# A change to a kernel

A Trainium2 kernel in raw Bass. Each change is traced through the code before it is run; then its result is given, and at the end why.

## The inputs

From the reference program:

~~~python
D_MODEL = 1024
BATCH = 1
SEQ = 256
DEPTH = 2
CHUNK = 64
Q_BLOCK = 128
PLE_DIM = 256
MLA_HEADS = 4
MLA_NOPE = 64
MLA_ROPE = 32
MLA_V = 64
MLA_Q_RANK = 192
MLA_KV_RANK = 128
ROPE_THETA = 10000.0
DIFF_HEADS = 4
DIFF_QK = 64
DIFF_V = 2 * DIFF_QK
SB_HEADS = 4
SB_D = 64
REL_BUCKETS = 32
REL_MAX_DIST = 128
N_EXPERTS = 16
N_GROUPS = 4
EXPERTS_PER_GROUP = N_EXPERTS // N_GROUPS
TOP_K = 2
D_EXPERT = 512
MLA_IN = MLA_Q_RANK + MLA_KV_RANK + MLA_ROPE
DIFF_IN = 2 * DIFF_HEADS * 2 * DIFF_QK + DIFF_HEADS * DIFF_V
SB_IN = 3 * SB_HEADS * SB_D
D_IN = MLA_IN + DIFF_IN + SB_IN
D_MIX = MLA_HEADS * MLA_V + DIFF_HEADS * DIFF_V + SB_HEADS * SB_D
DEEPNORM_ALPHA = (2 * DEPTH) ** 0.25
DEEPNORM_BETA = (8 * DEPTH) ** -0.25
EPS = 1e-5
NEG_INF = -1e30
GLA_HEADS = 4
GLA_DK = 128
GLA_DV = 128
GLA_QK = GLA_HEADS * GLA_DK
GLA_V = GLA_HEADS * GLA_DV
GLA_GATE_RANK = 16
GLA_GATE_NORM = 16.0
GLA_CHUNK = 64
GMLP_GROUPS = 4
GMLP_GROUP_CH = 128
GMLP_CHUNK = 128
MOBA_HEADS = 4
def setup_inputs(seed=0):
    out = dict(first_inputs(seed))
    for name, value in second_inputs(seed + 1).items():
        if name != "x":
            out[name + "_2"] = value
    return out
def setup_inputs(seed=0):
    import zlib
    import numpy as np
    out = dict(_drawn_inputs(seed))
    spreads = {}
    factors = {'mla_q_norm': 8.0,
     'mla_kv_norm': 4.767,
     'w_gate_up_2': 2.763,
     'b_gate_2': 7.772,
     'gla_norm_w_2': 27.333,
     'gmlp_ln_g_2': 51.629,
     'gmlp_ln_b_2': 48.596,
     'gmlp_b_s_2': 2.992}
    for name, (base, spread) in spreads.items():
        noise = np.random.default_rng([zlib.crc32(name.encode()), seed]).standard_normal(out[name].shape)
        drawn = base * np.exp(spread * noise) if base else spread * noise
        out[name] = __import__('jax').numpy.asarray(drawn.astype(out[name].dtype))
    for name, factor in factors.items():
        out[name] = (out[name] * factor).astype(out[name].dtype)
    return out
~~~

## The kernel

This version passes the check below. Parts that the changes do not touch are left out, as marked.

~~~python
from contextlib import ExitStack
import numpy as np
import concourse.mybir as mybir
F32 = mybir.dt.float32
F32R = mybir.dt.float32r
I32 = mybir.dt.int32
ALU = mybir.AluOpType
ACT = mybir.ActivationFunctionType
AX = mybir.AxisListType
P = 128
SLOTS = P // 2
GROUP = 4
# ... lines 13 to 169 left out
class Signals:
# ... lines 171 to 184 left out
    def landing(self, name, *label):
        return self.mark(name, *label, by=16)
    def also(self, name, *label):
        self.value[name, label] = self.count[name]
    def at(self, name, *label):
        return self.sem(name), self.value[name, label] if self.counted else 1
    def now(self, name):
        return self.sem(name), self.count.get(name, 0)
class Banks:
# ... lines 194 to 196 left out
    def restart(self):
        self.turn, self.former = 0, [()] * 8
    def hold(self, pe, label, banks, by):
        for sig, old in sorted({f for b in banks for f in self.former[b]}):
# ... lines 201 to 205 left out
    def take(self, pe, label, by, n=1, among=8):
        b = self.turn % among
        if b + n > among:
            b = 0
        self.turn = b + n
        return self.hold(pe, label, list(range(b, b + n)), by)
    def pairs(self):
        b = (self.turn + self.turn % 2) % 8
        self.turn = b + 4
        return b, (b + 2) % 8
    def wait_free(self, pe, bank):
        for sig, label in sorted({f for f in self.former[bank] if f}):
# ... lines 218 to 229 left out
def build(nc, a, out):
    with ExitStack() as ctx:
        def sb(name, shape, dt=F32):
# ... lines 233 to 236 left out
        sig = Signals(lambda name: ctx.enter_context(nc.semaphore(name)))
        banks = Banks(sig)
# ... lines 239 to 274 left out
        before = const[:, C_SBKEEP:C_SBKEEP + P]
# ... lines 276 to 374 left out
        def load_unit(sp, u):
# ... lines 376 to 387 left out
            sp.dma_start(u.whole, plan[u.u][1]).then_inc(*sig.landing(f"raw{u.raw}_loaded", u.u))
        def load_half(sp, u, half):
            ks = slice(4 * half, 4 * half + 4)
            sp.dma_start(u.whole[:, ks, :], plan[u.u][1][:, ks, :]).then_inc(*sig.landing(f"unit{u.u}_half{half}_loaded", u.u))
# ... lines 392 to 445 left out
        def project_T(pe, names, x, by, KC=KD, among=8, between=None, norm=None):
# ... lines 447 to 477 left out
        def project_T_wide(pe, names, x, by, KC=KD, among=8):
# ... lines 479 to 489 left out
        def project_rows(pe, label, names, n, x, by, among=8, at=None, between=None, norm=None, halfway=None):
# ... lines 491 to 495 left out
            for name in names:
# ... lines 497 to 499 left out
                if norm:
                    keep_clock(pe, banks.turn % among, 4)
# ... lines 502 to 548 left out
        def project_tiles(pe, names, x, by, among=8, norm=None):
            for name in names:
# ... lines 551 to 554 left out
                if norm:
                    keep_clock(pe, banks.turn % among, 4)
# ... lines 557 to 575 left out
        def rows_to_T(pe, label, first=0):
            for t in range(NT):
                keep_clock(pe, banks.turn % 4, 8 if t else first)
                turn_tile(pe, label, t)
        def turn_probs(pe, label, source, pairs, ok):
            pe.wait_ge(*ok)
            for i, b in enumerate(pairs):
                banks.hold(pe, f"{label} turn{i}", (b, b + 1), "dve_took" if i else "act_took")
# ... lines 584 to 586 left out
                last.then_inc(*sig.mark("ps", f"{label} turn{i}"))
# ... lines 588 to 595 left out
        def scores(pe, label, t, kq, at=None):
# ... lines 597 to 609 left out
        def rows_takes(e, feed, label, names, who, put, between=None):
# ... lines 611 to 742 left out
            dve.tensor_scalar(st[:, 0:4], st[:, 0:4], scale, None, ALU.mult).then_inc(*sig.mark(chain, f"{label} max"))
        def softmax_scalar(act, label, t, scale, st, dst, chain):
            view = score_view(banks.of(label), t)
            act.wait_ge(*sig.at(chain, f"{label} max"))
            for hd in range(4):
                last = act.activation(dst[:, hd, :], view[:, hd, :], ACT.Exp, bias=st[:, hd:hd + 1], scale=scale,
                                      accum_out=st[:, 4 + hd:5 + hd])
            last.then_inc(*sig.mark("act_took", label))
        def softmax_scale(dve, label, st, dst, n, chain):
            dve.wait_ge(*sig.at("act_took", label))
            dve.reciprocal(st[:, 8:12], st[:, 4:8]).then_inc(*sig.mark(chain))
            dve.wait_ge(*sig.now(chain))
            dve.tensor_tensor(dst, dst, bcast_last(st[:, 8:12], n), ALU.mult).then_inc(*sig.mark(chain, f"{label} probs"))
        def turn_takes(e, label, b, i, dst, put):
            e.wait_ge(*sig.at("ps", f"{label} turn{i}"))
            return put(dst[:, 2 * i:2 * i + 2, :], PS[:, b:b + 2, 0:384])
        def step(e, chain, ins, *label):
            ins.then_inc(*sig.mark(chain, *label))
            e.wait_ge(*sig.now(chain))
        pos_i = mem(3072, 2 * S).bitcast(I32).rearrange("p (a s) -> p a s", a=2)
        posk = mem(3072 + S, S)
        lam_in = mem(3584, 512).rearrange("p (j l n) -> p j l n", l=DEPTH, j=4)
        rw = mem(13312, KD * 16).rearrange("p (k e) -> p k e", k=KD)
        x_raw = mem(11264, KD * S).rearrange("p (k s) -> p k s", k=KD)
        posf = mem(4608, 512).rearrange("p (a s) -> p a s", a=2)
        ang, turns, red = mem(2048, 256), mem(2304, 256), (mem(2560, 256), mem(2816, 256))
        posq = small[:, 184:248].rearrange("p (t q) -> p t q", t=NT)
        past = tuple(v[:, c:c + 768].rearrange("p (q k) -> p q k", q=2) for v, c in (
            (opb_whole[0], 0), (opb_whole[1], 0), (opa_whole[0], 0), (opa_whole[0], 1024), (opa_whole[1], 0), (opa_whole[1], 1024),
            (arena, 11264), (arena, 12032)))
        bias_by_head = nc.dram_tensor("bias_by_head", (P, 4, 768), F32, kind="Internal").ap()
        def bias_landing(g):
            return (bias8.rearrange("p h k -> p (h k)") if g < 2 else mem(9216, 1536))[:, 768 * (g % 2):768 * (g % 2) + 768]
        TWO_PI = 6.283185307179586
        PI1 = 6.28125
        PI2 = float(np.float32(TWO_PI - PI1) - np.float32(np.float32(TWO_PI - PI1) % np.float32(2.0 ** -20)))
        PI3 = TWO_PI - PI1 - PI2
        MAGIC = 12582912.0
        def positions_sync(sp):
            for i, name in enumerate(("positions", "positions_2")):
                sp.dma_start(pos_i[:, i, :], a[name].rearrange("a s -> (a s)").partition_broadcast(P)).then_inc(
                    *sig.landing("positions_in", "all"))
        def tables_sync(sp):
            sp.dma_start(relb[:, :, :], a["bias_rows"]).then_inc(*sig.landing("tables_in"))
            sp.dma_start(const[:, C_COL:N_CONST], a["consts"][:, C_COL:N_CONST]).then_inc(*sig.landing("tables_in", "all"))
        def consts_sync(sp):
            sp.dma_start(const[:, 0:C_COL], a["consts"][:, 0:C_COL]).then_inc(*sig.landing("consts_in", "all"))
        def lambda_sync(sp):
            for j, n in enumerate(("q1", "k1", "q2", "k2")):
                sp.dma_start(lam_in[:, j, :, :].rearrange("p l n -> p (l n)"),
                             a["diff_lambda_" + n].rearrange("l n -> (l n)").partition_broadcast(P)).then_inc(
                    *sig.landing("small_in", "lambda"))
        def small_sync(sp):
            for dst, src in ((b1cols[:, :, 0], a["mla_q_norm"][:, 0:P]), (b1cols[0:64, :, 1], a["mla_q_norm"][:, P:Q_RANK]),
                             (b1cols[:, :, 2], a["mla_kv_norm"]), (b1cols[:, :, 3], a["diff_subln"]),
                             (b2cols[:, :, 4], a["gla_norm_w_2"])):
                sp.dma_start(dst, src.rearrange("l p -> p l")).then_inc(*sig.landing("small_in"))
            for l in range(DEPTH):
                sp.dma_start(b2cols[:, l, 0:4], a["b_gate_2"][l].rearrange("(c p) -> p c", p=P)).then_inc(
                    *sig.landing("small_in"))
            sp.dma_start(rb_row[:, :], a["router_b"].partition_broadcast(P)).then_inc(*sig.landing("small_in"))
            sp.dma_start(rw[:, :, :], a["router_w"].rearrange("(k p) e -> p k e", p=P)).then_inc(*sig.landing("small_in"))
            sp.dma_start(h[:, :, :], a["x"][0].rearrange("(t p) d -> p t d", p=P)).then_inc(*sig.landing("small_in", "all"))
        def tables_scalar(act):
            for g in range(4):
                name = f"bias {g}"
                act.wait_ge(*sig.at("ps", name))
                step(act, "act_took", act.activation(bias_landing(g).rearrange("p (q k) -> p q k", q=2),
                                                     PS[:, banks.of(name):banks.of(name) + 2, 0:384], ACT.Copy), name)
                act.dma_start(bias_by_head[:, g, :], bias_landing(g)).then_inc(*sig.landing("bias_out", "all"))
                yield
            act.wait_ge(*sig.at("bias_out", "all"))
            for j in range(4):
                act.dma_start(bias8[32 * j:32 * j + 32, :, :], bias_by_head[32 * j:32 * j + 16, :, :].rearrange(
                    "(h c) g (q k) -> (c g q) h k", h=4, q=2)).then_inc(*sig.landing("bias_in", "all"))
            yield
            sines(act, 0, red, "tab_dve")
            yield
            for l in range(DEPTH):
                act.wait_ge(*sig.at("tab_dve", f"lambda sums {l}"))
                act.activation(lam[:, l, 0:2], lam[:, l, 0:2], ACT.Exp).then_inc(*sig.mark("tab_act", f"lambda {l}"))
        def reduced_angles(dve, blk, ang, turns, red):
            c = "tab_dve"
            for part in range(2):
                r = red[part]
                step(dve, c, dve.tensor_scalar(turns, ang, 1.0 / TWO_PI, 0.25 * (1 - part), ALU.mult, ALU.add))
                step(dve, c, dve.tensor_scalar(turns, turns, MAGIC, None, ALU.add))
                step(dve, c, dve.tensor_scalar(turns, turns, MAGIC, None, ALU.subtract))
                yield
                step(dve, c, dve.scalar_tensor_tensor(r, turns, -PI1, ang, ALU.mult, ALU.add))
                step(dve, c, dve.scalar_tensor_tensor(r, turns, -PI2, r, ALU.mult, ALU.add))
                step(dve, c, dve.scalar_tensor_tensor(r, turns, -PI3, r, ALU.mult, ALU.add))
                yield
                if part == 0:
                    step(dve, c, dve.tensor_scalar(r, r, TWO_PI / 4, None, ALU.add))
                dve.tensor_scalar(r, r, 3.1415925, -3.1415925, ALU.min, ALU.max).then_inc(
                    *sig.mark(c, f"angle {blk}{part}"))
                yield
        def sines(act, blk, red, by):
            for part in range(2):
                act.wait_ge(*sig.at(by, f"angle {blk}{part}"))
                act.activation(rope_tab[:, 2 * blk + part, :], red[part], ACT.Sin,
                               scale=col(COL_SIGN) if part else 1.0).then_inc(*sig.mark("tab_act", f"rope {blk}"))
        def tables_vector(dve):
            c = "tab_dve"
            dve.wait_ge(*sig.at("positions_in", "all"))
            step(dve, c, dve.tensor_copy(posf, pos_i[:, :, :]))
            dve.tensor_copy(posk, posf[:, 0, :]).then_inc(*sig.mark(c, "positions"))
            yield
            dve.wait_ge(*sig.at("tables_in", "all"))
            step(dve, c, dve.tensor_tensor(relb[:, 0, :], relb[:, 0, :], relb[:, 1, :], ALU.subtract))
            dve.tensor_scalar(relb[:, 0, :], relb[:, 0, :], 8.0, None, ALU.mult).then_inc(*sig.mark(c, "bias steps"))
            yield
            dve.wait_ge(*sig.at("tab_pool", "positions"))
            for i in range(16):
                if i >= N_PAST and i % 4 == 0:
                    dve.wait_ge(*sig.at("ps", f"bias {(i - N_PAST) // 4}"))
                for t, k0, n in ((0, 0, P), (1, P, S)):
                    dve.scalar_tensor_tensor(past[i % N_PAST][:, :, k0:k0 + n], bcast_mid(posk[:, 0:n], 2), col(COL_STEP),
                                             bcast_last(posq[:, t, 2 * i:2 * i + 2], n), ALU.subtract, ALU.is_ge).then_inc(
                        *sig.mark(c, f"past {i}"))
                yield
            dve.wait_ge(*sig.at("small_in", "lambda"))
            for l in range(DEPTH):
                products = lam_in[:, 0::2, l, :]
                step(dve, c, dve.tensor_tensor(products, products, lam_in[:, 1::2, l, :], ALU.mult))
                dve.tensor_reduce(lam[:, l, 0:2], products, AX.X, ALU.add).then_inc(*sig.mark(c, f"lambda sums {l}"))
            yield
            step(dve, c, dve.tensor_scalar(ang, posf[:, 0, :], col(COL_INV1), None, ALU.mult))
            step(dve, c, dve.tensor_scalar(rope_tab[:, 3, :], posf[:, 1, :], col(COL_INV1 + 1), None, ALU.mult))
            halves = reduced_angles(dve, 0, ang, turns, red)
            take_steps(halves, 3)
            yield
            take_steps(halves, 5)
            yield
            dve.wait_ge(*sig.at("bias_in", "all"))
            for k0 in (64, 320):
                dve.tensor_tensor(bias8[0:64, :, k0:k0 + 64], bias8[0:64, :, k0:k0 + 64], bcast_mid(chunk_mask, 4),
                                  ALU.add).then_inc(*sig.mark(c, "bias"))
            yield
            for l in range(DEPTH):
                dve.wait_ge(*sig.at("tab_act", f"lambda {l}"))
                step(dve, c, dve.tensor_tensor(lam[:, l, 2:3], lam[:, l, 0:1], lam[:, l, 1:2], ALU.subtract))
                lam_init = 0.8 - 0.6 * float(np.exp(-0.3 * l))
                dve.tensor_scalar(lam[:, l, 3:4], lam[:, l, 2:3], lam_init, None, ALU.add).then_inc(*sig.mark(c, "lambdas"))
        def tables_gpsimd(pool):
            pool.wait_ge(*sig.at("tab_dve", "positions"))
            pool.wait_ge(*sig.now("mla_pool"))
            for c in range(4):
                for t in range(NT):
                    rows = slice(32 * c, 32 * c + 32)
                    of_block = posk[rows, P * t:P * t + P].rearrange("p (j x) -> p j x", j=4)[:, :, 8 * c:8 * c + 8]
                    step(pool, "tab_pool", pool.tensor_copy(
                        posq[rows, t, :].rearrange("p (g j q) -> p g j q", g=4, j=4),
                        of_block.rearrange("p j (g q) -> p g j q", q=2)), "positions")
# ... lines 898 to 903 stand in the diff
                    for j in range(4):
                        last = pe.matmul(PS[32 * j:32 * j + 32, b + q, 0:384], relb.rearrange("p a n -> p (a n)"),
                                         past[(4 * g + j) % N_PAST][:, q, :], start=True, stop=True)
                last.then_inc(*sig.mark("ps", f"bias {g}"))
                yield
        T0, T2, T1, T3 = (mem(1536 * i, 1536).rearrange("p (h n) -> p h n", h=4) for i in range(4))
        dqT = mem(6144, 1024).rearrange("p (c s) -> p c s", c=4)
        dkT = mem(7168, 1024).rearrange("p (c s) -> p c s", c=4)
        dv = mem(8192, 1024).rearrange("p (t h d) -> p t h d", t=NT, h=4)
        sqkT = mem(9216, 1024).rearrange("p (c s) -> p c s", c=4)
        sv = mem(10240, 512).rearrange("p (t h d) -> p t h d", t=NT, h=4)
        T0f = T0.rearrange("p h n -> p (h n)")
        crow = T0f[:, 0:640].rearrange("p (t n) -> p t n", t=NT)
        cqT = T0f[:, 640:1152].rearrange("p (c s) -> p c s", c=2)
        ckvT = T0f[:, 1152:1408]
        qf = mem(10752, 1024).rearrange("p (h s) -> p h s", h=4)
        kf = mem(11776, 1024).rearrange("p (h s) -> p h s", h=4)
        mv = mem(12800, 512).rearrange("p (t h d) -> p t h d", t=NT, h=4)
        su_q = pslot[:, 0:1024].rearrange("p (k h n) -> p k h n", k=2, h=4)
        su_kv = pslot[:, 1024:1536].rearrange("p (h n) -> p h n", h=4)
        su_kn = pslot[:, 1536:1792].rearrange("p (h n) -> p h n", h=4)
        su_vn = pslot[:, 1792:2048].rearrange("p (h n) -> p h n", h=4)
        kraw, kr, kr2 = mem(12800, S)[0:32, :], mem(12800, S)[64:96, :], mem(13056, S)[64:96, :]
        latent_T = mem(13056, S)[0:64, :]
        qr, qr2 = dqT[64:96, :, :], dkT[64:96, :, :]
        z, sp_, ex = T0, T1, T2
        M1, MT = T3, T2
        A1, A2, AT = T1, T2, T3
        orow1 = mem(6144, 1024).rearrange("p (t h d) -> p t h d", t=NT, h=4)
        y_raw = [mem(7168 + 512 * t, 512).rearrange("p (h s) -> p h s", h=4) for t in range(NT)]
        keep = bcast_mid(const[:, C_SBKEEP:C_SBKEEP + P], 4)
        sneg = bcast_mid(const[:, C_SBNEG:C_SBNEG + P], 4)
        ms = small[:, 16:32]
        st_mla = [small[:, 112 + 12 * t:124 + 12 * t] for t in range(NT)]
        st_diff = [[small[:, 32 + 24 * m + 12 * t:44 + 24 * m + 12 * t] for t in range(NT)] for m in range(2)]
        so1 = small[:, 80:112]
        def sb_q(hd):
            return sqkT[64 * (hd % 2):64 * (hd % 2) + 64, hd // 2, :]
        def sb_k(hd):
            return sqkT[64 * (hd % 2):64 * (hd % 2) + 64, 2 + hd // 2, :]
        def half_rows(b, hd):
            return PS[64 * (hd % 2):64 * (hd % 2) + 64, b, (hd // 2) * S:(hd // 2 + 1) * S]
        def tensor_block1(pe, tables, l):
            L = lambda *names: tuple(f"{n} {l}" for n in names)
            n_ = lambda name: f"{name} {l}"
            if l == 0:
                pe.wait_ge(*sig.at("warm", "tile"))
                for _ in range(30):
                    pe.matmul(PS[:, 7, 0:P], bias8[:, 0, 0:P], bias8[:, 0, P:2 * P], start=True, stop=True)
                project_first_unit(pe, units[0])
            else:
                project_rows(pe, n_("mla 0"), L("mla 0"), 256, hT, "act_took", among=4, norm=f"ln2 {l - 1}")
                project_T(pe, L("diff q0"), hT, "act_took")
            project_T(pe, L("diff q1"), hT, "act_took")
            for name in ("diff k0", "diff k1"):
                project_T(pe, L(name), hT, "act_took")
                take_steps(tables, 1)
            if l == 0:
# ... lines 962 to 967 stand in the diff
                                     k == KD - 1, k == 0)
            last.then_inc(*sig.mark("ps", n_("mla 1")))
            sig.also("ps", n_("mla 1 r"))
            take_steps(tables, 1)
            if l == 0:
                pe.wait_ge(*sig.at("consts_in", "all"))
            pe.wait_ge(*sig.at("act_took", n_("mla 1 r")))
            b = banks.take(pe, n_("mla 1 c"), "act_took")
            for t in range(NT):
                last = transpose(pe, PS[:, b, t * 64:t * 64 + 64], latent_T[:, t * P:(t + 1) * P])
            last.then_inc(*sig.mark("ps", n_("mla 1 c")))
            banks.turn = 1
            project_T(pe, L("sb q"), hT, "act_took")
            for taken in ("diff q0", "diff q1", "diff k0", "diff k1"):
                pe.wait_ge(*sig.at("act_took", n_(taken)))
            for t in range(NT):
                n = seg(t)[1]
                both = [banks.hold(pe, n_(f"diff s{t}{m}"), ((2 + m,), (4 + 2 * m, 5 + 2 * m))[t], "act_took") for m in range(2)]
                for hd in range(4):
                    for m, b in enumerate(both):
                        r = slice(64 * m, 64 * m + 64)
                        last = pe.matmul(score_view(b, t)[:, hd, :], dqT[r, hd, t * P:(t + 1) * P], dkT[r, hd, 0:n], start=True,
                                         stop=True)
                        if hd == 3:
                            last.then_inc(*sig.mark("ps", n_(f"diff s{t}{m}")))
            banks.turn = 0
            project_T(pe, L("sb k"), hT, "act_took")
            for t in range(NT):
                pe.wait_ge(*sig.at("mla_dve", n_(f"rows {t}")))
                b = banks.take(pe, n_(f"crow T{t}"), "act_took")
                transpose(pe, PS[:, b, 0:P], crow[:, t, 0:P])
                transpose(pe, PS[0:64, b, P:2 * P], crow[:, t, P:Q_RANK])
                transpose(pe, PS[:, b, 2 * P:3 * P], crow[:, t, Q_RANK:]).then_inc(*sig.mark("ps", n_(f"crow T{t}")))
            project_rows(pe, n_("sb v"), L("sb v"), 256, hT, "act_took", at=(3, 0))
            pe.wait_ge(*sig.at("mla_pool", n_("up weights")))
            pe.wait_ge(*sig.at("act_took", n_("crow T1")))
            b = banks.hold(pe, n_("mla v"), (1,), "act_took")
            for t in range(NT):
                last = pe.matmul(PS[:, b, t * S:(t + 1) * S], ckvT[:, t * P:(t + 1) * P],
                                 su_vn.rearrange("p h n -> p (h n)"), start=True, stop=True)
            last.then_inc(*sig.mark("ps", n_("mla v")))
            b = banks.hold(pe, n_("mla k"), (2,), "act_took")
            for c in range(2):
                last = pe.matmul(PS[:, b, c * S:(c + 1) * S], su_kn[:, 2 * c:2 * c + 2, :].rearrange("p h n -> p (h n)"),
                                 ckvT, start=True, stop=True)
            last.then_inc(*sig.mark("ps", n_("mla k")))
            b = banks.hold(pe, n_("mla qv"), (4, 5), "act_took dve_took")
            for hd in range(4):
# ... lines 1016 to 1019 left out
            turn_probs(pe, n_("diff"), A1, (6, 2), sig.at("diff_dve", n_("probs 1")))
# ... lines 1021 to 1050 left out
            pe.wait_ge(*sig.at("mla_dve", n_("q rope")))
# ... lines 1052 to 1059 left out
            pe.wait_ge(*sig.at("diff_dve", n_("rows")))
# ... lines 1061 to 1067 left out
            pe.wait_ge(*sig.at("diff_dve", n_("y lo 0")))
            accumulate_rows(pe, L("w_o 1"), opa, 2, n_("ln1"), False, False,
                            midway=lambda: pe.wait_ge(*sig.at("diff_dve", n_("y lo 1"))))
            turn_probs(pe, n_("mla"), M1, (0, 2), sig.at("mla_dve", n_("mla s1") + " probs"))
# ... lines 1072 to 1083 left out
            banks.turn = 1
# ... lines 1085 to 1094 left out
        def scalar_block1(act, feed, tables, l):
# ... lines 1096 to 1110 left out
            project_takes(act, feed, L("diff q1"), "act_took", into(dqT[:, 2:4, :]))
# ... lines 1112 to 1139 left out
            if l == 0:
                act.wait_ge(*sig.at("small_in", "all"))
                act.wait_ge(*sig.at("consts_in", "all"))
# ... lines 1143 to 1145 left out
            def diff_exp(t, m):
                k0, n = seg(t)
                softmax_scalar(act, n_(f"diff s{t}{m}"), t, 0.125, st_diff[m][t], (A1, A2)[m][:, :, k0:k0 + n], "diff_dve")
# ... lines 1149 to 1196 left out
            def mla_exp(t):
                k0, n = seg(t)
                softmax_scalar(act, n_(f"mla s{t}"), t, float((64 + 32) ** -0.5), st_mla[t], M1[:, :, k0:k0 + n], "mla_dve")
# ... lines 1200 to 1223 left out
                    act.wait_ge(*sig.at("ps", name))
                    copy(ple[:, t, 512 * half:512 * half + 512], PS[:, banks.of(name), :]).then_inc(*sig.mark("act_took", name))
                if half == 0:
                    turned_hi(act, n_("ln1"), 0)
                    norm_squares(act, n_("ln1"), 1)
            turned_hi(act, n_("ln1"), 1)
            feed(n_("ple proj"))
        def vector_block1(dve, feed, tables, l):
            L = lambda *names: tuple(f"{n} {l}" for n in names)
            n_ = lambda name: f"{name} {l}"
            copy = dve.tensor_copy
            if l > 0:
                feed(n_("mla 0"))
            if l == 0:
                feed.split_until(2)
                take_steps(tables, 2)
            feed(n_("diff q0"))
            take_steps(tables, 4)
            feed(n_("diff q1"))
            take_steps(tables, 4)
            feed(n_("diff k0"))
            take_steps(tables, 4)
            feed(n_("diff k1"))
            take_steps(tables, 4)
            if l == 0:
                feed(n_("mla 0"))
            take_steps(tables, 1)
            feed(n_("mla 1"))
            take_steps(tables, 2)
            c = "mla_dve"
            def k_rope():
                dve.wait_ge(*sig.at("act_took", n_("mla 1 r")))
                if l == 0:
                    dve.wait_ge(*sig.at("tab_act", "rope 0"))
                dve.tensor_tensor(kr, kraw, cos1[0:32, :], ALU.mult).then_inc(*sig.mark(c))
                step(dve, c, dve.stream_shuffle(kr2, kraw, SWAP_HALVES))
                step(dve, c, dve.tensor_tensor(kr2, kr2, sin1[64:96, :], ALU.mult))
                dve.tensor_tensor(kf[64:96, :, :], bcast_mid(kr, 4), bcast_mid(kr2, 4), ALU.add).then_inc(
                    *sig.mark(c, n_("k rope")))
            if l > 0:
                k_rope()
            dve.wait_ge(*sig.at("junk_act", n_("mla squares")))
            ms4 = ms[:, 0:4].rearrange("p (t j) -> p t j", j=2)
            dve.tensor_scalar(ms4[:, :, 0], ms4[:, :, 0], 1.0 / Q_RANK, None, ALU.mult).then_inc(*sig.mark(c))
            step(dve, c, dve.tensor_scalar(ms4[:, :, 1], ms4[:, :, 1], 1.0 / KV_RANK, None, ALU.mult))
            dve.tensor_scalar(ms[:, 4:8], ms[:, 0:4], 1.0, EPS_LN, ALU.mult, ALU.add).then_inc(*sig.mark(c, n_("mla var")))
            dve.wait_ge(*sig.at("mla_pool", n_("rstd")))
            for t in range(NT):
# ... lines 1272 to 1279 stand in the diff
            c = "diff_dve"
            def diff_max(t, m):
                k0, n = seg(t)
                softmax_vector(dve, n_(f"diff s{t}{m}"), t, 0.125, st_diff[m][t],
                               lambda v: dve.tensor_tensor(v, v, bias8[:, :, k0:k0 + n], ALU.add), c)
            def diff_probs(t):
                k0, n = seg(t)
                s1, s2 = A1[:, :, k0:k0 + n], A2[:, :, k0:k0 + n]
                for m in range(2):
                    dve.wait_ge(*sig.at("act_took", n_(f"diff s{t}{m}")))
                    step(dve, c, dve.reciprocal(st_diff[m][t][:, 8:12], st_diff[m][t][:, 4:8]))
                f2 = st_diff[1][t][:, 8:12]
                step(dve, c, dve.scalar_tensor_tensor(f2, f2, lam[:, l, 3:4], st_diff[0][t][:, 4:8], ALU.mult, ALU.mult))
                step(dve, c, dve.tensor_tensor(s2, s2, bcast_last(f2, n), ALU.mult))
# ... lines 1294 to 1304 stand in the diff
            if l == 0:
                dve.wait_ge(*sig.at("rw_act", 0))
                lo_part(dve, rw_s[1][:, :, :], rw[:, :, :], rw_s[0][:, :, :]).then_inc(*sig.mark("rw_dve", 0))
            take_steps(tables, 1)
            if l == 0:
                dve.wait_ge(*sig.at("tab_dve", "lambdas"))
            diff_probs(0)
# ... lines 1312 to 1317 stand in the diff
            dve.tensor_tensor(qr, qv[64:96, :, :], bcast_mid(cos1[64:96, :], 4), ALU.mult).then_inc(*sig.mark(c))
            step(dve, "dve_took", dve.tensor_tensor(qr2, qv[96:128, :, :], bcast_mid(sin1[96:128, :], 4), ALU.mult), n_("mla qv"))
            dve.wait_ge(*sig.now(c))
            dve.tensor_tensor(qf[64:96, :, :], qr, qr2, ALU.add).then_inc(*sig.mark(c, n_("q rope")))
            turn_takes(dve, n_("diff"), 2, 1, AT, copy).then_inc(*sig.mark("dve_took", n_("diff") + " turn1"))
            c = "sb_dve"
            dve.wait_ge(*sig.at("act_took", n_("sb z1")))
            dve.scalar_tensor_tensor(ex, z, -1.0, z, ALU.mult, ALU.max).then_inc(*sig.mark(c, n_("minus size")))
            feed(n_("diff v0"))
            dve.wait_ge(*sig.at("sb_act", n_("log")))
            step(dve, c, dve.scalar_tensor_tensor(sp_, z, 0.0, ex, ALU.max, ALU.add))
            for q0 in (0, S):
                dve.tensor_tensor(sp_[:, :, q0:q0 + P], sp_[:, :, q0:q0 + P], keep, ALU.mult).then_inc(
                    *sig.mark(c, n_("softplus")))
            for q0 in (0, S):
                dve.tensor_tensor(z[:, :, q0:q0 + P], z[:, :, q0:q0 + P], sneg, ALU.add).then_inc(
                    *sig.mark(c, n_("logits masked")))
            feed(n_("diff v1"))
            c = "diff_dve"
            def mla_max(t):
                k0, n = seg(t)
                softmax_vector(dve, n_(f"mla s{t}"), t, float((64 + 32) ** -0.5), st_mla[t], lambda v: dve.tensor_tensor(
                    v[0:64, :, n - 64:n], v[0:64, :, n - 64:n], bcast_mid(chunk_mask, 4), ALU.add), "mla_dve")
            def mla_probs(t):
                k0, n = seg(t)
                softmax_scale(dve, n_(f"mla s{t}"), st_mla[t], M1[:, :, k0:k0 + n], n, "mla_dve")
            dve.wait_ge(*sig.at("sb_dve", n_("logits masked")))
            for i in range(2):
                dve.wait_ge(*sig.at("ps", n_(f"sb later {i}")))
                zi = z[:, 2 * i:2 * i + 2, :]
                dve.tensor_tensor(zi, zi, PS[:, 4 + 2 * i:6 + 2 * i, 0:384], ALU.subtract).then_inc(
                    *sig.mark("dve_took", n_("sb later")))
            dve.wait_ge(*sig.at("junk_act", n_("diff squares")))
            dve.tensor_scalar(so1[:, 8:16], so1[:, 0:8], 1.0 / P, EPS_LN, ALU.mult, ALU.add).then_inc(*sig.mark(c, n_("diff var")))
            dve.wait_ge(*sig.at("diff_pool", n_("rstd")))
            lam_init = 0.8 - 0.6 * float(np.exp(-0.3 * l))
            over_sum = small[:, 32:56].rearrange("p (t n) -> p t n", t=NT)[:, :, 8:12]
            rstd8 = so1[:, 16:24].rearrange("p (t h) -> p t h", t=NT)
            step(dve, c, dve.scalar_tensor_tensor(rstd8, rstd8, 1.0 - lam_init, over_sum, ALU.mult, ALU.mult))
            o8 = orow1.rearrange("p t h d -> p (t h) d")
            dve.tensor_tensor(o8, o8, bcast_last(so1[:, 16:24], P), ALU.mult).then_inc(*sig.mark(c, n_("rows")))
            dve.wait_ge(*sig.at("act_took", n_("sb y")))
            lo_part(dve, opa[1][:, 6:8, :], one_bank(banks.of(n_("sb y")), 2), opa[0][:, 6:8, :]).then_inc(
                *sig.mark("dve_took", n_("sb y")))
            mla_max(0)
            for t in range(NT):
                s = slice(t * P, (t + 1) * P)
                dve.wait_ge(*sig.at("diff_act", n_(f"y hi {t}")))
# ... lines 1366 to 1379 left out
            if l == 0:
                dve.wait_ge(*sig.at("small_in", "all"))
            norm_vector(dve, n_("ln1"), ALPHA)
            feed(n_("ple proj"))
        def gpsimd_block1(pool, l):
# ... lines 1385 to 1394 left out
            pool.wait_ge(*sig.at("mla_dve", n_("mla var")))
            rstd(pool, ms[:, 8:12], ms[:, 4:8]).then_inc(*sig.mark("mla_pool", n_("rstd")))
            pool.wait_ge(*sig.at("diff_dve", n_("diff var")))
# ... lines 1398 to 1420 left out
        def tensor_experts(pe, l):
# ... lines 1422 to 1504 left out
            def turn_hidden(e_):
                b = banks.take(pe, n_(f"turn {e_}"), "dve_took", among=4)
# ... lines 1507 to 1509 left out
                last.then_inc(*sig.mark("ps", n_(f"turn {e_}")))
# ... lines 1511 to 1552 left out
            banks.turn = 0
# ... lines 1554 to 1580 left out
        def scalar_experts(act, feed, l):
# ... lines 1582 to 1614 left out
            def turn_hidden(e_):
                name = n_(f"turn {e_}")
                act.wait_ge(*sig.at("ps", name))
                if e_ > 0:
                    act.wait_ge(*sig.at("dve_took", n_(f"turn {e_ - 1}")))
# ... lines 1620 to 1702 left out
        def vector_experts(dve, feed, l):
# ... lines 1704 to 1748 left out
            def turn_hidden(e_):
                name = n_(f"turn {e_}")
# ... lines 1751 to 1789 left out
        def tensor_again(pe, l):
# ... lines 1791 to 1800 left out
            for e_ in range(N_EXP):
# ... lines 1802 to 1813 left out
                last.then_inc(*sig.mark(c, f"turn {e_}"))
                pe.wait_ge(*sig.at(v, f"turn {e_}"))
# ... lines 1816 to 1829 left out
        def vector_again(dve, l):
# ... lines 1831 to 1837 left out
            for e_ in range(N_EXP):
# ... lines 1839 to 1842 left out
                dve.wait_ge(*sig.at(e, f"turn {e_}"))
                dve.tensor_copy(again_hT.rearrange("p t k s -> p t (k s)"), PS[:, 0:2, :]).then_inc(*sig.mark(c, f"turn {e_}"))
# ... lines 1845 to 1847 left out
        def sync_again(sp, l):
            for e_ in range(N_EXP):
                sp.wait_ge(*(sig.at(f"again{l}_pe", f"down {e_ - 1}") if e_ else sig.at(f"again{l}_dve", "ready")))
                for j, n in enumerate(("gate", "up")):
                    sp.dma_start(again_w[j].rearrange("p (k n) -> p k n", k=KD),
                                 a["w_" + n][l, e_].rearrange("(p k) n -> p k n", p=P)).then_inc(
                        *sig.landing(f"again{l}_up_in", e_))
                sp.wait_ge(*sig.at(f"again{l}_pe", f"up {e_}"))
                sp.dma_start(again_w[0].rearrange("p (k n) -> p k n", k=4),
                             a["w_down"][l, e_].rearrange("(k p) n -> p k n", p=P)).then_inc(
                    *sig.landing(f"again{l}_down_in", e_))
# ... lines 1859 to 1888 left out
        def tensor_block2(pe, l):
# ... lines 1890 to 1893 left out
            project_T(pe, L("gla q0", "gla q1"), hT, "act_took")
# ... lines 1895 to 1952 left out
            project_T(pe, L("mix q0", "mix q1"), hT, "act_took")
# ... lines 1954 to 1994 left out
            banks.turn = 0
# ... lines 1996 to 2012 left out
        def scalar_block2(act, feed, l):
# ... lines 2014 to 2027 left out
            for i, name in enumerate(L("gla q0", "gla q1")):
# ... lines 2029 to 2073 left out
            for i, name in enumerate(L("mix q0", "mix q1")):
# ... lines 2075 to 2143 left out
        def vector_block2(dve, feed, l):
# ... lines 2145 to 2150 left out
            feed(*L("gla q1", "gla k0"))
# ... lines 2152 to 2213 left out
            feed(n_("mix q1"))
# ... lines 2215 to 2299 left out
            feed(*L("w_out 0", "w_out 1", "w_out 2"))
            norm_vector(dve, n_("ln1b"), ALPHA)
            feed(n_("w_out 3"))
            for i in range(N_STAGE + 1):
                if i < N_STAGE:
                    feed(n_(f"ff1 {i}"))
                    dve.wait_ge(*sig.at("act_took", n_(f"ff1 {i}" if i else "ff1 0 turned")))
                    dve.tensor_tensor(relu2[i % 2], relu_t[i % 2], relu_t[i % 2], ALU.mult).then_inc(
                        *sig.mark("ff_dve", n_(f"square {i}")))
                    q = 2 * (i % 4)
                    dve.wait_ge(*sig.at("ff_act", n_(f"up {i}")))
                    lo_part(dve, opa[1][:, q:q + 2, :], relu2[i % 2], opa[0][:, q:q + 2, :]).then_inc(
                        *sig.mark("ff_dve", n_(f"up {i}")))
                if 0 < i < N_STAGE:
                    feed(n_(f"ff2 {i - 1}"))
            norm_vector(dve, n_("ln2b"), ALPHA, turned=l + 1 < DEPTH)
            feed(n_(f"ff2 {N_STAGE - 1}"))
        def gpsimd_block2(pool, l):
            L = lambda *names: tuple(f"{n} {l}" for n in names)
            n_ = lambda name: f"{name} {l}"
            pool.wait_ge(*sig.at("act_took", n_("gla at")))
            for r0 in (0, 64):
                half = at_[r0:r0 + 64, :, :]
                pool.affine_select(out=half, in_=half, compare_op=ALU.is_ge, fill=0.0, base=0, pattern=[[0, 8], [1, 64]],
                                   channel_multiplier=-1).then_inc(*sig.mark("gla_pool", n_("lower half")))
                pool.wait_ge(*sig.now("gla_pool"))
            pool.wait_ge(*sig.at("gla_dve", n_("var")))
            rstd(pool, so2[:, 16:24], so2[:, 8:16]).then_inc(*sig.mark("gla_pool", n_("rstd")))
            pool.wait_ge(*sig.at("params_in", n_("gmlp")))
            pool.affine_select(out=sg_ws, in_=sg_ws, compare_op=ALU.is_ge, fill=0.0, base=0, pattern=[[0, 4], [1, P]],
                               channel_multiplier=-1).then_inc(*sig.mark("gmlp_pool", n_("causal")))
            for t in range(NT):
                pool.wait_ge(*sig.at("gmlp_dve", n_(f"var {t}")))
                rstd(pool, sz[t][:, 4:5], sz[t][:, 3:4]).then_inc(*sig.mark("gmlp_pool", n_(f"rstd {t}")))
            norm_gpsimd(pool, n_("ln1b"))
            norm_gpsimd(pool, n_("ln2b"))
        def x_in(sp, half):
            sp.dma_start(x_raw[:, 4 * half:4 * half + 4, :], a["xT"][512 * half:512 * half + 512, :].rearrange(
                "(k p) s -> p k s", p=P)).then_inc(*sig.landing(f"x_half{half}_in", "all"))
        def param(sp, label, *pairs):
            for dst, src in pairs:
                sp.dma_start(dst, src).then_inc(*sig.landing("params_in", label))
        def up_params(sp, l):
            wq = a["mla_w_uq"][l].rearrange("r (h n) -> r h n", h=4)
            if l:
                sp.wait_ge(*sig.at("norm_dve", f"ln2 {l - 1} new1"))
            param(sp, f"up {l}", (su_q[:, 0, :, 0:96], wq[0:P, :, :]), (su_q[0:64, 1, :, 0:96], wq[P:Q_RANK, :, :]),
                  (pslot[:, 1024:1536], a["mla_w_ukv"][l]))
# ... lines 2348 to 2354 stand in the diff
                    small_sync(sp)
            if name == "w_o 0":
                sp.wait_ge(*sig.at("ps", f"mla qv {l}"))
                sp.wait_ge(*sig.at("mla_pool", f"up weights {l}"))
                norm_params(sp, f"ln1 {l}", a["ln1_g"][l], a["ln1_b"][l])
                sp.wait_ge(*sig.at("ps", f"mla s1 {l}"))
                sp.dma_start(pT, a["pT"][l].rearrange("(k p) s -> p k s", p=P)).then_inc(*sig.landing("p_in", l))
            if (name, l) in (("diff q0", 1), ("gla v1", 0)):
                layer = 0 if name == "diff q0" else 1
                late = max((u for u in units if u.raw == AT_PARAMS and u.name[-1] == str(layer)), key=lambda u: u.u)
                sp.wait_ge(*sig.at("ps", late.name))
                norm_params(sp, f"ln2 {layer}", a["ln2_g"][layer], a["ln2_b"][layer])
            if name == "gla q1":
                sp.wait_ge(*sig.at("norm_dve", "ln2 1 new1" if l == 0 else "ln2b 0 new1"))
                param(sp, f"lr {l}", (lr_up[0:16, :], a["w_gate_up_2"][l]), (lr_up[16:32, :], a["w_gate_up_2"][l]),
                      (lr_raw, a["w_in_2"][l][:, GLR:GLR + 16].rearrange("(k p) n -> p k n", p=P)))
            if name == "gmlp v0":
                sp.wait_ge(*sig.at("ps", f"gate pre {l}"))
                sp.wait_ge(*sig.at("lr_dve", l))
                param(sp, f"gmlp {l}", (sg_g, a["gmlp_ln_g_2"][l].partition_broadcast(P)),
                      (sg_b, a["gmlp_ln_b_2"][l].partition_broadcast(P)),
                      (sg_ws, a["gmlp_w_sT"][l].rearrange("g s t -> s g t")),
                      (pslot[:, 1536:2048], a["gmlp_b_s_2"][l].rearrange("g t -> (g t)").partition_broadcast(P)))
            if name == "w_out 0":
                sp.wait_ge(*sig.at("dve_took", f"gmlp vs {l}"))
                norm_params(sp, f"ln1b {l}", a["ln1_g_2"][l], a["ln1_b_2"][l])
            if name == "ff1 4":
                sp.wait_ge(*sig.at("norm_dve", f"ln1b {l} new1"))
                norm_params(sp, f"ln2b {l}", a["ln2_g_2"][l], a["ln2_b_2"][l])
        def sync_program(sp):
            first, ends = N_HALVED, [place["diff q1 1"], place["gla q1 0"]]
            for half in range(2):
                x_in(sp, half)
                load_half(sp, units[0], half)
            for half in range(2):
                load_half(sp, units[1], half)
            positions_sync(sp)
            tables_sync(sp)
            for half in range(2):
                load_half(sp, units[2], half)
            consts_sync(sp)
            for l, end in enumerate(ends):
                for u in units[first:end]:
                    before_unit(sp, u.name[:-2], int(u.name[-1]))
                    load_unit(sp, u)
                first = end
                sp.wait_ge(*sig.at("route_dve", f"flag {l}"))
                yield
# ... lines 2403 to 2407 left out
            for t in range(NT):
                for c in (0, 512):
                    sp.wait_ge(*sig.at("norm_dve", f"ln2b {DEPTH - 1} new{t}{c // 512}"))
                    sp.dma_start(out[0, t * P:(t + 1) * P, c:c + 512], h[:, t, c:c + 512]).then_inc(
                        *sig.landing("out_stored", "all"))
            sp.wait_ge(*sig.at("out_stored", "all"))
# ... lines 2414 to 2425 left out
        def scalar_program(act):
            feed, tables = Feed(act, split_scalar), tables_scalar(act)
            for i in range(2):
                act.wait_ge(*sig.at(f"x_half{i}_in", "all"))
# ... lines 2430 to 2492 left out
        sig.restart(counted=True)
# ... lines 2494 to 2518 left out
~~~

## The check

Each version is built for the chip and then run in the instruction-level simulator with its race detector on. The run must end, and the outputs must be finite and agree with the reference within bounds. A version can fail by a data race, a semaphore race, a deadlock, NaN or inf, wrong values, a read of memory that it has not written, or a refusal by the build. The simulator fills memory that was never written with NaN and refuses most reads of bytes that still belong to an earlier tile.

## Change 1, to the kernel above

~~~diff
--- before.py
+++ after.py
@@ -898,6 +898,8 @@
         def tables_tensor(pe):
             pe.wait_ge(*sig.at("tab_dve", "bias steps"))
             for g in range(4):
+                if g == 3:
+                    banks.turn = 6
                 b = banks.take(pe, f"bias {g}", "act_took", n=2)
                 pe.wait_ge(*sig.at("tab_dve", f"past {4 * g + 3}"))
                 for q in range(2):
@@ -962,6 +964,8 @@
                 project_rows(pe, n_("mla 0"), L("mla 0"), 256, hT, "act_took")
                 take_steps(tables, 1)
             u = use(pe, n_("mla 1"))
+            if l == 0:
+                banks.turn = 0
             b = banks.take(pe, n_("mla 1 r"), "act_took")
             for k in range(KD):
                 last = weights_still(pe, PS[0:96, b, 0:S], u, at_k(u.pair, k, 0, 96), at_k(hT, k, 0, S), k == 0,
@@ -1272,8 +1276,7 @@
                 dve.tensor_scalar(crow[:, t, 0:Q_RANK], crow[:, t, 0:Q_RANK], ms[:, 8 + 2 * t:9 + 2 * t], None, ALU.mult)
                 dve.tensor_scalar(crow[:, t, Q_RANK:], crow[:, t, Q_RANK:], ms[:, 9 + 2 * t:10 + 2 * t], None,
                                   ALU.mult).then_inc(*sig.mark(c, n_(f"rows {t}")))
-            if l > 0:
-                feed(n_("sb q"))
+            feed(n_("sb q"))
             take_steps(tables, 1)
             if l == 0:
                 dve.wait_ge(*sig.at("tab_dve", "bias"))
@@ -1294,11 +1297,6 @@
                 dve.tensor_tensor(s1, s1, s2, ALU.subtract).then_inc(*sig.mark(c, n_(f"probs {t}")))
             diff_max(0, 0)
             diff_max(0, 1)
-            if l == 0:
-                c = "mla_dve"
-                k_rope()
-                c = "diff_dve"
-                feed(n_("sb q"))
             diff_max(1, 0)
             diff_max(1, 1)
             feed(n_("sb k"))
@@ -1312,6 +1310,8 @@
             feed(n_("sb v"))
             diff_probs(1)
             c = "mla_dve"
+            if l == 0:
+                k_rope()
             dve.wait_ge(*sig.at("ps", n_("mla qv")))
             qv = two_banks(banks.of(n_("mla qv")))
             dve.wait_ge(*sig.at(c, n_("k rope")))
@@ -2348,7 +2348,7 @@
         def norm_params(sp, label, g, b):
             param(sp, label, (pslot[:, 0:D], g.partition_broadcast(P)), (pslot[:, D:2 * D], b.partition_broadcast(P)))
         def before_unit(sp, name, l):
-            if name == ("diff q1" if l else "sb q"):
+            if name == ("diff q1" if l else "sb v"):
                 up_params(sp, l)
                 if l == 0:
                     lambda_sync(sp)
~~~

### Trace

1. The hunks in order:
   - `tables_tensor` sets `banks.turn = 6` before `bias 3`.
   - At layer 0, `banks.turn = 0` precedes `mla 1 r`.
   - DVE calls `feed("sb q")` right after the rows, for both layers.
   - The layer-0 `k_rope()` and the old feed between the `diff_max` calls go away.
   - The layer-0 `k_rope()` comes back after `diff_probs(1)`, with `c = "mla_dve"`.
   - SP issues `up_params`, `lambda_sync` and `small_sync` before unit `sb v` instead of `sb q`.

2. Banks at layer 0. Assume one bank per `project_T` and two for `project_rows`, as `at=(3, 0)` suggests. Then q0, through `project_first_unit` with two banks, takes 0-1, q1 and k0 take 2 and 3, `bias 0` takes 4-5, k1 takes 6, `bias 1` wraps to 0-1, `mla 0` takes 2-3 and `bias 2` takes 4-5. Formerly `mla 1 r` took 6, `bias 3` took 0-1 and `mla 1 c` took 2. Now they take 0, 6-7 and, by wrap from turn 8, 0.

3. Can bank 0 be overwritten early? `take` ends in `hold`, which goes over `self.former[b]` for the chosen bank whatever set the turn. The second use is also preceded by `pe.wait_ge(*sig.at("act_took", n_("mla 1 r")))`. After that `banks.turn = 1` gives `sb q` bank 1, the scores take 2, 3, 4-5 and 6-7, and `sb k` takes 0. `bias 3` goes through hold before scores reuse 6-7. Readers use `banks.of(name)`, so they follow the new numbers.

4. Does the hold of 6-7 by `bias 3` form a cycle? It waits for `diff k1`, which ACT takes earlier in its own program. `mla 1 r` waits for `bias 1`, an older result. Neither points forward.

5. The moved lambda DMA. DVE steps are 2+4+4+4+4 = 18 after `diff k1`: two opening yields and sixteen `past` yields. Step 19, after `feed("mla 0")`, waits `small_in lambda`. SP now reaches that DMA only after issuing the loads of `sb q` and `sb k`. Does either load need a split that DVE makes after step 19?

6. In the old code, `diff_max(0, 0)` preceded `feed("sb q")`, while PE projects `sb q` before those scores. A feed therefore runs ahead of its named unit. `split_until(2)` suggests a lead of two, with `feed("mla 0")` splitting `sb q` and `feed("diff k1")` splitting `mla 1`. `sb k` reuses the slot of `diff k0`, already split. `before_unit` runs before `load_unit`, so the wait for the slot of `sb v` does not stand in front of the lambda DMA. The bodies of Feed and `load_unit` are left out; the printed order shows no cycle.

7. `lambda_sync` writes `mem(3584, 512)`, inside A1. A1 is first written by the exp following `diff_max(0, 0)`, which DVE issues after the lambda products, and exp waits for its max mark. The DMA lands before those products because DVE waits for it. `up_params` at l = 0 writes `pslot` later than before and still ahead of the w_o parameters, so the `params_in` order is unchanged. Gamma columns and `h` are guarded by `small_in all`.

8. The earlier `feed("sb q")` needs PE to finish `mla 1`, which precedes the scores and does not need `diff_max`. No cycle.

9. The later `k_rope`. It reads `kraw = mem(12800, S)[0:32]` and writes `kr`, `kr2` there; `mv = mem(12800, 512)` covers both. ACT takes `mla v` into that range, by `banks.hold(..., "act_took")`. Can the copy run before `k_rope`? At layer 1, `k_rope` precedes `rows`, and PE waits for rows through crow T. At layer 0 `rows` precedes `k_rope`, so that chain does not order them. Formerly the s10 max came after `k_rope` and could order ACT; now it does not. Only an ACT wait on `k rope` closes this, and ACT's lines 1149 to 1196 are left out.

10. If that wait exists, is it reachable? `k_rope` needs `mla 1 r`, `rope 0`, the exps and PE's `sb k`, all ahead of `mla v`. No printed line puts those behind the copy. The q-rope adds still wait for `k rope`, and PE's MLA scores wait for `q rope`, later in DVE order, so `kf[64:96]` is ready.

11. `past[7]` spans 12032 to 12800, overlapping `kf`. Moving `k_rope` later only widens the distance from the `bias 3` matmuls.

12. Weighing: banks, DMAs and feeds close on the printed lines. The riskiest access is the `mv` copy against `k_rope`'s reads of `kraw`; a data race is the alternative, resting on an unprinted ACT line. The printed lines prove no fault, so the forecast is a pass with real doubt.

Verdict before the run: it passes the check (chance of passing: 60 in 100).

### Result

The version failed with a semaphore race.

~~~text
SemaphoreRace: DVE (I-868) waits for semaphore $118 small_in >= 64, which can be met by SP (I-82) (incremented it to 16), SP (I-83) (incremented it to 32), SP (I-84) (incremented it to 48), SP (I-85) (incremented it to 64) and also by SP (I-92) (incremented it to 176), SP (I-93) (incremented it to 192), SP (I-94) (incremented it to 208), SP (I-95) (incremented it to 224): on hardware the wait may pass after either.
~~~

## Trying a fix

DVE's wait is `sig.at("small_in", "lambda")` in `tables_vector`. `lambda_sync` issues the four counted DMAs, I-82 to I-85, reaching 4 × 16 = 64. `small_sync` follows at once with 5 + 2 + 3 = 10 DMAs on the same semaphore, up to 224; the message names its last four, I-92 to I-95. Nothing orders those increments after DVE's wait or after the first four, so 64 may be reached while lambda data is missing. The changed condition in `before_unit`, `sb v` for `sb q`, exposed this; likely the old place left the increments behind a load that DVE had already awaited. The repair must order the ten after the four. An SP wait between the two calls does so, keeps the new place, and needs no further semaphore.

~~~diff
--- before.py
+++ after.py
@@ -2353,4 +2353,5 @@
                 if l == 0:
                     lambda_sync(sp)
+                    sp.wait_ge(*sig.at("small_in", "lambda"))
                     small_sync(sp)
             if name == "w_o 0":
~~~

SP issues `small_sync` only after the full 64, so its increments come after everything that DVE's wait counts. SP waits only for its own four DMAs, already issued, so no cycle arises, and the counts of 64 and 224 stay. The remaining risk is the fault that step 9 weighs: the later `k_rope` reads `kraw`, and the `mla v` copy into `mv` may no longer be ordered behind it. That rests on unprinted ACT lines and keeps the chance moderate. Chance of passing: 66 in 100.

The patched version failed with a data race.

~~~text
RaceCondition: Single-core race (core 0)
READ(arena) without proper synchronization with prior op WRITE(arena) which is Activation instruction #82, but this READ is only synchronized with Activation instructions through #79.
Prior Instruction I-468 : ACT Activation wait:S[ps]>=23 out=[dt.float32@arena_set+12800:[[13568, 128], [1, 512]]] in=[dt.float32@PS_set+512:[[4096, 128], [1, 512]], 0, 1, 0] func=ActivationFunctionType.Copy  update:S[act_took]++1
Current Instruction I-996 : DVE TensorTensor wait:S[tab_act]>=2 out=[dt.float32@arena_set+881152:[[13568, 32], [1, 256]]] in=[dt.float32@arena_set+12800:[[13568, 32], [1, 256]], dt.float32@rope_tab_set:[[1024, 32], [1, 256]]] op=AluOpType.mult  update:S[mla_dve]++1
~~~

### A second try, on top of the first

The semaphore race is gone; the run now shows a second fault that it hid, the doubt of step 9. ACT's I-468, #82, copies PSUM into `mv`, columns 12800 to 13311 of `arena`. DVE's I-996 is the first multiply of `k_rope` and reads `kraw` there, rows 0 to 31, synchronized with ACT only through #79. Nothing makes the copy wait for `k_rope`. In the passing kernel `k_rope()` preceded `diff_max(1, 0)`, so ACT's exp, waiting for that max, likely carried the order to the later copy. The line that moved it behind `diff_probs(1)` is the fault. The layer-0 call can be placed before a DVE mark that ACT awaits ahead of the copy. Its former place does so. A PE wait before `mla v` would also protect `kraw`, but would add a dependence of PE on DVE's feeds.

~~~diff
--- before.py
+++ after.py
@@ -1298,4 +1298,8 @@
             diff_max(0, 0)
             diff_max(0, 1)
+            if l == 0:
+                c = "mla_dve"
+                k_rope()
+                c = "diff_dve"
             diff_max(1, 0)
             diff_max(1, 1)
@@ -1311,6 +1315,4 @@
             diff_probs(1)
             c = "mla_dve"
-            if l == 0:
-                k_rope()
             dve.wait_ge(*sig.at("ps", n_("mla qv")))
             qv = two_banks(banks.of(n_("mla qv")))
~~~

The layer-0 `k_rope` again precedes the maxima of `diff s10` and `diff s11`, as in the passing kernel, while the new banks, the early `feed("sb q")` and the later DMAs stay. The 21 table steps before it include both angles, so `rope 0` is reachable, and the switches of `c` keep each chain's marks on its own semaphore. What remains is a hidden fault in the moved feed, DMAs or banks, which the printed lines do not show. Chance of passing: 87 in 100.

The patched version passed the check.

The pass confirms both repairs together: SP's wait orders the ten increments after the four, and `k_rope` is ordered before the `mv` copy again; it was not run on a chip. The patch cures both faults. It gives up the late `k_rope` and the free issue of `small_sync` behind the lambda DMAs. "must order the ten after the four" is too strong: a semaphore for the four alone would also do. "The 21 table steps before it" are 22. The former protections, marked likely, are guesses at left-out lines. A load awaited by DVE could have protected the old wait only if it was issued after the lambda DMAs, as that of `sb q` was, so "behind a load" has the order the wrong way round.

## Why change 1 failed

A wait for at least a count is safe against an uncounted increment when that increment is ordered after the wait, or after the increments that the wait counted. The Trainium skill's DMA page says that DMAs in flight on one semaphore can fill each other's count, and that completion is not FIFO per issuing engine. The kernel before the change shared the semaphore too; its protection was likely the load of `sb q`, awaited in a feed, but the lines that would show it are left out. With the change, DVE on a chip could multiply stale `lam_in`. On HWDGE a DMA on k < 16 engines even adds 16 − k at once.

For the second fault, a writer on another engine has to be ordered after the last reader of the bytes. A PSUM mark that `mla v` is ready says nothing of `kraw`.

The trace in hindsight. Step 7 went wrong: "The DMA lands before those products because DVE waits for it." It took a threshold for the landing of four particular DMAs. Adding up every printed increment of `small_in` would have shown that the wait asks for less than the total. Step 5 followed the moved DMAs only for a cycle, and step 12 then said that the DMAs "close on the printed lines", which is false for this wait.

Step 9 found the second fault: the late `k_rope` loses its order against the `mv` copy. Its "Only an ACT wait on `k rope` closes this" is too narrow, because a PE wait before `mla v` would close it too. The second run reported exactly that race, so the left-out ACT lines hold no sufficient wait. Step 12 called it the riskiest access and still forecast a pass. The patched version puts `k_rope()` back before `diff_max(1, 0)`.

To carry over. When a change moves a group of DMAs relative to a consumer's wait, total every increment of that semaphore. If the wait asks for less than the total, find what orders the later increments after the wait, or after the increments that it counts, or what else protects it, as the load of `sb q` likely did here before the change; issue order on the queue alone does not. When a change moves a reader later, find the wait that still holds back the next writer of its bytes.
